# A change to a kernel

A Trainium2 kernel in raw Bass. Each change is traced through the code before it is run; then its result is given, and at the end why.

## The inputs

From the reference program:

~~~python
D_MODEL = 1024
BATCH = 1
SEQ = 256
DEPTH = 1
ATTN_HEAD_DIM = 64
ATTN_HEADS = D_MODEL // ATTN_HEAD_DIM
ATTN_KV_HEADS = ATTN_HEADS // 4
ATTN_GROUP = ATTN_HEADS // ATTN_KV_HEADS
WINDOW = 128
MLSTM_HEADS = 8
MLSTM_V_DIM = D_MODEL // MLSTM_HEADS
MLSTM_QK_DIM = MLSTM_V_DIM // 2
MLSTM_CHUNK = 64
CONV_WIDTH = 4
GATE_SOFTCAP = 15.0
D_FF = ((8 * D_MODEL // 3 + 127) // 128) * 128
FFN_RESIDUAL_WEIGHT = 0.5
NORM_EPS = 1e-6
SZ_AQ = ATTN_HEADS * ATTN_HEAD_DIM
SZ_AK = ATTN_KV_HEADS * ATTN_HEAD_DIM
SZ_AV = ATTN_KV_HEADS * ATTN_HEAD_DIM
SZ_MQ = MLSTM_HEADS * MLSTM_QK_DIM
SZ_MK = MLSTM_HEADS * MLSTM_QK_DIM
SZ_MV = MLSTM_HEADS * MLSTM_V_DIM
SZ_MO = MLSTM_HEADS * MLSTM_V_DIM
SZ_MI = MLSTM_HEADS
SZ_MF = MLSTM_HEADS
SZ_GATES = 2 * D_MODEL
F_OFFSET = SPLIT_POINTS[7]
IN_WIDTH = SPLIT_POINTS[8] + SZ_GATES
MEM_TOKENS = 256
EPS = 1e-6
GLA_HEADS = 4
GLA_DK = 64
GLA_DV = 128
GLA_GATE_RANK = 16
GLA_GATE_NORM = 16.0
GLA_CHUNK = 64
MLA_HEADS = 8
MLA_V = 64
def setup_inputs(seed=0):
    out = dict(first_inputs(seed))
    for name, value in second_inputs(seed + 1).items():
        if name != "x":
            out[name + "_2"] = value
    return out
def setup_inputs(seed=0):
    import zlib
    import numpy as np
    out = dict(_drawn_inputs(seed))
    spreads = {}
    factors = {'attn_sinks': 7.427,
     'mlstm_head_norm': 2.941,
     'norm_mix_2': 3.087,
     'gla_gate_b_2': 2.87,
     'gla_out_norm_2': 7.546,
     'mla_q_a_norm_2': 8.0,
     'mla_kv_a_norm_2': 8.0,
     'mla_q_norm_2': 8.0,
     'mla_k_norm_2': 8.0,
     'norm_xa_2': 8.0,
     'norm_mem_2': 8.0,
     'xa_q_norm_2': 8.0,
     'xa_k_norm_2': 8.0,
     'norm_ffn_2': 13.47,
     'ffn_conv_b_2': 18.749}
    for name, (base, spread) in spreads.items():
        noise = np.random.default_rng([zlib.crc32(name.encode()), seed]).standard_normal(out[name].shape)
        drawn = base * np.exp(spread * noise) if base else spread * noise
        out[name] = __import__('jax').numpy.asarray(drawn.astype(out[name].dtype))
    for name, factor in factors.items():
        out[name] = (out[name] * factor).astype(out[name].dtype)
    return out
~~~

## The kernel

This version passes the check below. Parts that the changes do not touch are left out, as marked.

~~~python
import numpy as np
import concourse.bass as bass
from concourse import mybir
from contextlib import ExitStack
P = 128
T = 256
TB = T // P
D = 1024
DC = D // P
FF = 2816
FC = FF // P
FP = FC // 2
SLAB = 11 * 256
VEC_LOADS, SMALL_LOADS = 27, 12
EPS = 1e-6
NEG = -1.0e30
C_ID, C_ONE = 0, 128
C_PREV, C_OWN, C_ZERO, C_OWN2 = 256, 384, 512, 768
C_RESET, C_GLA, C_HOT = 896, 1152, 1280
C_INV, C_EPS = 1344, 1360
C_ALL = 1361
V_FFN1, V_MIX, V_FFN2, V_FINAL, V_MIX2, V_XA, V_MEM, V_FFN3 = 0, 8, 16, 24, 32, 40, 48, 56
V_BQ, V_BK, V_BMQK, V_BMO, V_BG = 64, 72, 74, 82, 90
V_HEAD, V_GATEB, V_GLA, V_QA, V_KVA, V_XQ, V_XK, V_MLAQ, V_MLAK = 106, 114, 116, 117, 119, 120, 121, 122, 123
# ... lines 25 to 28 left out
I_AQ, I_AK, I_AV, I_MQK, I_MV, I_MO, I_MI, I_G = 0, 1024, 1280, 1536, 2560, 3584, 4608, 4624
# ... lines 30 to 48 left out
    for kind, signals, each, stages in kinds:
        for sig, n in zip(signals, each):
# ... lines 51 to 68 left out
        for sig, n in order:
# ... lines 70 to 73 left out
MIX = 20
# ... lines 75 to 90 left out
def build(nc, A, consts, out):
    f32, f32r, i32 = mybir.dt.float32, mybir.dt.float32r, mybir.dt.int32
    ALU, ACT = mybir.AluOpType, mybir.ActivationFunctionType
    MUL, ADD, SUB, MAX, MIN = ALU.mult, ALU.add, ALU.subtract, ALU.max, ALU.min
    SLAB0, ACC0, SLABS = first_numbers()
    ctx = ExitStack()
    with ctx:
        def sb(name, shape, dt=f32, scope=ctx):
            return scope.enter_context(nc.sbuf_tensor(name, shape, dt))
        sems = {}
        def S(name):
            name = SHARED.get(name, (name, 0))[0]
            if name not in sems:
                sems[name] = ctx.enter_context(nc.semaphore("s_" + name))
            return sems[name]
        def signal(name, count):
            return S(name), SHARED.get(name, (name, 0))[1] + count
# ... lines 108 to 110 left out
        xT = sb("xT", [P, DC, T])
        xn = sb("xn", [P, DC, T])
        sq = sb("sq", [P, 4, 512])
        cst = sb("cst", [P, C_ALL])
        vec = sb("vec", [P, 256])
        std = sb("std", [P, 512])
        rstd = sb("rstd", [P, 512])
        bav = sb("bav", [P, 256])
        with ExitStack() as sc:
            bmv = sb("bmv", [P, 1024], scope=sc)
        with ExitStack() as sc:
# ... lines 122 to 133 stand in the diff
        stmp = sb("stmp", [P, 2, 512])
        vv = sb("vv", [P, 4])
        root = sb("root", [P, 4])
        rcol = sb("rcol", [P, 4])
# ... lines 138 to 166 left out
        alf = sb("alf", [P, TB, 8])
# ... lines 168 to 173 stand in the diff
        rxk = sb("rxk", [P, 2, 4])
# ... lines 175 to 180 left out
        ah = sb("ah", [P, DC, T], f32r)
        al = sb("al", [P, DC, T], f32r)
        with ExitStack() as sc:
            xraw = sb("xraw", [P, TB, D], scope=sc)
        with ExitStack() as sc:
            sigo = sb("sigo", [P, 8, T], scope=sc)
# ... lines 187 to 218 stand in the diff
            hh = sb("hh", [P, FC, T], f32r, scope=sc)
# ... lines 220 to 258 left out
        L = [ctx.enter_context(nc.psum_tensor(f"acc{i}", [P, 512], f32)) for i in range(2)]
        Q = [ctx.enter_context(nc.psum_tensor(f"part{i}", [P, 512], f32)) for i in range(6)]
# ... lines 261 to 270 stand in the diff
            return t[:, 2 * j:2 * j + 2, :].rearrange("p c t -> p (c t)")
        def rpair(t, j):
            return t[:, :, :].rearrange("p c t -> p (c t)")[:, bass.ds(j * 512, 512)]
        def f(ap):
            return ap.bitcast(f32)
# ... lines 276 to 285 stand in the diff
            return ap.rearrange("p (h a) -> p h a", a=1).broadcast_to([P, ap.shape[1], n])
        factor = rstd[:, 0:T].rearrange("p (a t) -> p a t", a=1).broadcast_to([P, 2, T])
# ... lines 288 to 291 left out
        def slab_used(eng, s, i=0, half=1):
            eng.wait_ge(*signal("w_used", 2 * s + half + 1 + 4 * i))
        def acc_freed(eng, n, i=0):
            eng.wait_ge(*signal(f"acc_free{n % 2}", n // 2 + 1 + i))
# ... lines 296 to 326 left out
        def split_hi(act, s, i=0, only=None):
            if s >= SLABS:
                return
            loaded(act, s, i)
            slot = s % 2
            if s in EXTRA:
                slab_used(act, s - 2)
                todo = parts(EXTRA[s], wh, slot)
                for n, (d, r) in enumerate(todo):
                    ins = nc.scalar.activation(d, r, ACT.Copy)
                ins.then_inc(S("w_hi"), 2)
                return
            nk, nw = shape_of(s)
            for half, (a, b) in enumerate(halves(nk)):
                if only is not None and half != only:
                    continue
                if s >= 2:
                    slab_used(act, s - 2, i, half if shape_of(s - 2) == (nk, nw) and s - 2 not in EXTRA else 1)
                nc.scalar.activation(wh[:, slot, a * nw:b * nw], raw[:, slot, a * nw:b * nw],
                                     ACT.Copy).then_inc(S("w_hi"), 1)
        def split_lo(dve, s, i=0, only=None):
            if s >= SLABS:
                return
            slot = s % 2
            if s in EXTRA:
                dve.wait_ge(*signal("w_hi", 2 * s + 2))
                for (d, r), (h, _) in zip(parts(EXTRA[s], wl, slot), parts(EXTRA[s], wh, slot)):
                    ins = nc.vector.tensor_tensor(d, r, f(h), SUB)
                ins.then_inc(S("w_lo"), 2)
                return
            nk, nw = shape_of(s)
            for half, (a, b) in enumerate(halves(nk)):
                if only is not None and half != only:
                    continue
                dve.wait_ge(*signal("w_hi", 2 * s + half + 1 + 4 * i))
                nc.vector.tensor_tensor(wl[:, slot, a * nw:b * nw], raw[:, slot, a * nw:b * nw],
                                        f(wh[:, slot, a * nw:b * nw]), SUB).then_inc(S("w_lo"), 1)
        block = ctx.enter_context(nc.Block())
        @block.sync
        def _(sp):
# ... lines 367 to 370 left out
            def load(s, i, src, kind=None):
                if s >= 2:
                    sp.wait_ge(*signal("w_lo", 2 * s - 2 + 4 * i))
                nk, nw = shape_of(s)
                if kind == "pe":
                    d = raw[:, s % 2, 0:8 * 160].rearrange("p (k c) -> p k c", k=8)
                elif kind == "uq":
                    d = raw[:, s % 2, 0:1536].rearrange("p (k c) -> p k c", k=2)
                elif kind == "ukv":
                    d = raw[:, s % 2, 0:1024]
                else:
                    d = raw[:, s % 2, 0:nk * nw].rearrange("p (k c) -> p k c", k=nk)
                sp.dma_start(d, src).then_inc(S(f"raw{s % 2}"), 16)
            def many(name, w, first):
                s0, count = SLAB0[name], dict((n, c) for n, c, _ in STAGES)[name]
                def body(i):
                    for r in range(2):
                        load(s0 + r, i, w[:, :, bass.ds(first + i * 512 + r * 256, 256)])
                if count > 2:
                    with sp.Fori(0, count // 2) as i:
                        body(i)
                else:
                    body(0)
# ... lines 394 to 417 left out
            def feed_forward(up, down, gate_w, up_w, down_w):
# ... lines 419 to 421 left out
                if s0 == 0:
                    load(0, 0, g[:, :, 0:256])
                    load(1, 0, u[:, :, 0:256])
                    sp.dma_start(cst[:, 256:C_ALL], consts[:, 256:C_ALL]).then_inc(S("consts"), 16)
                    gains_and_biases()
                with sp.Fori(1 if s0 == 0 else 0, FP) as i:
                    for r, w in ((0, g), (1, u)):
                        sp.wait_ge(*signal("w_lo", 2 * (s0 + r) - 2 + 4 * i))
                        d = raw[:, (s0 + r) % 2, 0:2048].rearrange("p (k c) -> p k c", k=8)
                        sp.dma_start(d, w[:, :, bass.ds(i * 256, 256)]).then_inc(S(f"raw{(s0 + r) % 2}"), 16)
                d = down_w.rearrange("(k p) c -> p k c", p=P)
                s0 = SLAB0[down]
                with sp.Fori(0, 4) as i:
                    for r in range(2):
                        load(s0 + r, i, d[:, 11 * r:11 * r + 11, bass.ds(i * 256, 256)])
            feed_forward("f1u", "f1d", A["ffn1_w_gate"][0], A["ffn1_w_up"][0], A["ffn1_w_down"][0])
# ... lines 438 to 450 stand in the diff
            load(s0, 0, win2[:, :, J_CKV:J_CKV + 160], "pe")
            load(s0 + 1, 0, win2[:, :, J_CQ:J_CQ + 256])
# ... lines 453 to 469 left out
        def _(pe):
            mm = nc.tensor.matmul
            def normed_input(st):
                return lambda k: k % 2 == 0 and pe.wait_ge(*signal(st + "_lo", k // 2 + 1))
# ... lines 474 to 559 left out
            def attention(st, units, scores, prob, probT, values, outputs):
# ... lines 561 to 578 left out
                def do_outputs(u):
# ... lines 580 to 582 left out
                    bank = Q[4 + u % 2]
                    for lo, hi, o0, hs in outputs:
                        for b in range(units[u]):
# ... lines 586 to 588 left out
                            ins = mm(bank[lo:hi, o0:o0 + P * len(hs)], v, x, start=b == 0 and o0 == 0,
# ... lines 590 to 612 stand in the diff
            pe.wait_ge(*signal("x_in", 16))
            def transpose_in(src, st, banks=Q[0:4]):
# ... lines 615 to 637 left out
            product(s, 0, 8, n, ah, al)
            open_acc(n + 1)
# ... lines 640 to 657 stand in the diff
                return (aq[p0:p0 + 64, hd // 2, blk * P:(blk + 1) * P],
                        akd[p0:p0 + 64, g, 0:(blk + 1) * P])
            at_scores, at_transposes, at_outputs = attention(
# ... lines 661 to 675 stand in the diff
            for m in range(MIX):
                u, odd = divmod(m, 2)
# ... lines 678 to 734 stand in the diff
            def memory_in(q, r):
# ... lines 736 to 739 left out
            def key_sums():
                pe.wait_ge(*signal("la_sq", 1))
                for b in range(TB):
                    mm(Q[1][:, b:b + 1], sq[:, 2, b * P:(b + 1) * P], ones[:, 0:1], start=b == 0, stop=True,
                       skip_group_check=True)
# ... lines 745 to 1021 left out
        def _(act):
# ... lines 1023 to 1126 left out
            win = A["w_in"][0].rearrange("(k p) c -> p k c", p=P)
# ... lines 1128 to 1150 left out
            feed_forward("f1u", "f1d", "n1", then=sines,
                         part=lambda j: norm_part("n2", V_MIX, from_accs("f1d"), j))
            stage_loop("wq", 4, None, st="n2")
            stage_loop("wkv", 2, None)
            def sigmoid(m):
                name, v, dst, k = ("wmo", V_BMO, sigo, m - 8) if m < 12 else ("wg", V_BG, gate, m - 12)
                acc_freed(act, ACC0[name] + k)
                for half in range(2):
# ... lines 1159 to 1164 stand in the diff
                u, odd = divmod(m, 2)
                split_hi(act, s_mix + m + 1)
# ... lines 1167 to 1169 left out
                    sigmoid(m - 1)
# ... lines 1171 to 1218 stand in the diff
                act.wait_ge(*signal("mg", k + 1))
                A_(pairs(ch, k), mgs[:, :], ACT.Copy).then_inc(S("mg_hi"), 1)
# ... lines 1221 to 1440 left out
            for j in range(2):
                act.wait_ge(*signal("xo_T", 2))
                A_(pairs(mh, j), Q[2 + j][:, :], ACT.Copy).then_inc(S("xo_hi"), 1)
            updating("xo", lambda j: norm_part("n8", V_FFN3, from_accs("xo"), j))
            feed_forward("f3u", "f3d", "n8", conv=True)
            for k in range(2):
                act.wait_ge(*signal("res_ps", 2 * k + 1))
                A_(res[:, k, 0:512], Q[2 * k][:, :], ACT.Copy).then_inc(S("resa"), 1)
        @block.vector
        def _(dve):
            V = nc.vector
            steps = [0]
            def link(ins, n=1):
# ... lines 1454 to 1463 stand in the diff
                    ins = V.scalar_tensor_tensor(xl[:, c, :], src[:, c, :], col(g + c), f(xh[:, c, :]), MUL, SUB)
# ... lines 1465 to 1482 left out
            def lows(st, src, xh, xl, n, j0=0):
                for j in range(n):
                    dve.wait_ge(*signal(st + "_hi", j + 1))
                    V.tensor_tensor(pairs(xl, j0 + j), pairs(src, j0 + j), f(pairs(xh, j0 + j)), SUB)\
                        .then_inc(S(st + "_lo"), 1)
# ... lines 1488 to 1558 left out
            def attention(st, units, prob, scale, mask, yout, sink=None):
# ... lines 1560 to 1583 left out
                def leave(u):
# ... lines 1585 to 1592 stand in the diff
                dve.wait_ge(*signal("x_ps", j + 1))
                V.tensor_copy(pairs(xT, j), Q[j][:, :]).then_inc(S("x_ok"), 1)
# ... lines 1595 to 1598 left out
            def narrow_inputs():
                dve.wait_ge(*signal("vec_ps", 1))
                V.tensor_copy(vec[:, 8:VEC0], Q[4][:, 8:VEC0])
                link(V.tensor_copy(vec[:, P:P + VEC1], Q[4][:, P:P + VEC1]))
# ... lines 1603 to 1610 stand in the diff
                V.tensor_scalar(nsink[:, 0:16], nsink[:, 0:16], -1.0, None, MUL)
# ... lines 1612 to 1676 left out
            conv_in = with_bias("wmqk", lambda k: pad[:, 2 * k:2 * k + 2, 3:T + 3], V_BMQK)
# ... lines 1678 to 1686 stand in the diff
                if m >= 10:
                    dve.wait_ge(*signal("sig", m - 9))
                scaled_out(name, k, two_t(stmp[:, k % 2, :]))
            def conv(c):
                part = std[:, (c % 2) * T:(c % 2 + 1) * T]
# ... lines 1692 to 1699 left out
            def m_gates():
                dve.wait_ge(*signal("m_e", 2))
                link(V.tensor_tensor_scan(Gc[:, :], cst[0:8, C_ONE:C_ONE + 1].broadcast_to([8, T]), lse[:, :], 0.0, MUL, ADD))
                V.scalar_tensor_tensor(ai[:, :], ti[:, 0:T], 15.0, Gc[:, :], MUL, ADD).then_inc(S("m_a"), 1)
                dve.wait_ge(*signal("m_a", 1))
                V.tensor_tensor_scan(Mx[:, :], cst[0:8, C_ONE:C_ONE + 1].broadcast_to([8, T]), ai[:, :], 0.0, MUL, MAX)\
# ... lines 1706 to 1718 stand in the diff
                if not odd and u < 8:
# ... lines 1720 to 1728 stand in the diff
                if not odd and 1 <= u <= 8:
                    leave(u - 1)
                if m == 0:
                    dve.wait_ge(*signal("pad0", 1))
# ... lines 1733 to 1737 left out
                    for_sigmoid(m)
# ... lines 1739 to 1799 stand in the diff
            for k in range(4):
# ... lines 1801 to 1803 left out
                V.tensor_tensor(mgb[:, :], L[n % 2][:, :], pairs(gate, 4 + k), MUL).then_inc(free_sem(n), 1)
                acc_freed(dve, n)
                V.tensor_tensor(mgs[:, :], mgb[:, :], pairs(gate, k), ADD).then_inc(S("mg"), 1)
                dve.wait_ge(*signal("mg_hi", k + 1))
                V.tensor_tensor(pairs(cl, k), mgs[:, :], f(pairs(ch, k)), SUB).then_inc(S("mg_lo"), 1)
# ... lines 1809 to 2122 left out
        def _(pool):
            G = nc.gpsimd
            def norm_pairs(st):
                for j in range(1, 4):
# ... lines 2127 to 2129 left out
                    G.tensor_tensor(sq[:, 0, :], sq[:, 0, :], sq[:, j, :], ADD).then_inc(S(st + "_ps"), 1)
                    if st == "n5":
                        if j > 1:
                            pool.wait_ge(*signal("n5_ps2", j - 1))
                        G.tensor_tensor(pairs(xn, 0), pairs(xn, 0), pairs(xn, j), ADD).then_inc(S("n5_ps2"), 1)
            def feed_forward(up):
                with pool.Fori(0, FP) as i:
                    pool.wait_ge(*signal(up + "_si", i + 1))
                    G.tensor_tensor(two_t(sil[:, :]), two_t(sil[:, :]), factor, MUL).then_inc(S(up + "_sr"), 1)
            norm_pairs("n1")
            feed_forward("f1u")
# ... lines 2141 to 2152 stand in the diff
            feed_forward("f2u")
            norm_pairs("n5")
            pool.wait_ge(*signal("n5_ss", 1))
            G.memset(att[:, :, :], 0.0).then_inc(S("att0"), 1)
# ... lines 2157 to 2160 left out
            G.memset(gpad[:, :, 0:2], 0.0).then_inc(S("gpad0"), 1)
            feed_forward("f3u")
def kernel(**inputs):
# ... lines 2164 to 2167 left out
    for name, a in inputs.items():
        a = np.ascontiguousarray(a)
        arrays[f"in_{name}"] = a
        A[name] = nc.dram_tensor(f"in_{name}", a.shape, mybir.dt.from_np(a.dtype), kind="ExternalInput").ap()
# ... lines 2172 to 2178 left out
~~~

## The check

Each version is built for the chip and then run in the instruction-level simulator with its race detector on. The run must end, and the outputs must be finite and agree with the reference within bounds. A version can fail by a data race, a semaphore race, a deadlock, NaN or inf, wrong values, a read of memory that it has not written, or a refusal by the build. The simulator fills memory that was never written with NaN and refuses most reads of bytes that still belong to an earlier tile.

## Change 1, to the kernel above

~~~diff
--- before.py
+++ after.py
@@ -122,12 +122,10 @@
             xkt = sb("xkt", [P, 2, 512], scope=sc)
         with ExitStack() as sc:
             stt_ = sb("stt_", [P, 3, 2, P], scope=sc)
-        keep = ctx.enter_context(ExitStack())
-        rh = sb("rh", [8, 512], f32r, scope=keep)
-        rl = sb("rl", [8, 512], f32r, scope=keep)
-        idr = sb("idr", [8, 8], f32r)
+        w1 = sb("w1", [P, 8, P])
         nsink = sb("nsink", [P, 32])
         wif = sb("wif", [P, DC, 16])
+        wifw = sb("wifw", [P, DC, 40])
         walr = sb("walr", [P, DC, 16])
         w2g = sb("w2g", [16, 256])
         bif = sb("bif", [8, 4])
@@ -168,6 +166,8 @@
         bet = sb("bet", [P, TB, 8])
         ssq = sb("ssq", [P, TB, 8])
         nF = sb("nF", [P, TB, 8])
+        dcol = sb("dcol", [P, TB, 8])
+        ssm = sb("ssm", [P, TB, 8])
         gss = sb("gss", [P, TB, 4])
         grs = sb("grs", [P, TB, 4])
         xss = sb("xss", [P, 2, 4])
@@ -187,32 +187,31 @@
             gate = sb("gate", [P, 16, T], scope=sc)
             with ExitStack() as s2:
                 aq = sb("aq", [P, 8, T], scope=s2)
-                mv = sb("mv", [P, TB, D], scope=s2)
-                akd = sb("akd", [P, 4, T], scope=s2)
-                av = sb("av", [P, TB, 256], scope=s2)
-                pad = sb("pad", [P, 8, T + 3], scope=s2)
-                gtok = sb("gtok", [P, TB, 16], scope=s2)
-                acol = sb("acol", [P, TB, 8], scope=s2)
-                ti = sb("ti", [8, 512], scope=s2)
-                lse = sb("lse", [8, T], scope=s2)
-                Gc = sb("Gc", [8, T], scope=s2)
-                ai = sb("ai", [8, T], scope=s2)
-                Mx = sb("Mx", [8, T], scope=s2)
-                gm = sb("gm", [8, T], scope=s2)
-                en = sb("en", [8, T], scope=s2)
-                rden = sb("rden", [8, T], scope=s2)
                 with ExitStack() as s3:
                     prob1 = sb("prob1", [P, 2, 4, T], scope=s3)
+                    mv = sb("mv", [P, TB, 8, P + 1], scope=s3)
                     probT1 = sb("probT1", [P, 2, 512], scope=s3)
-                with ExitStack() as s3:
-                    wm = sb("wm", [P, 8, 384], scope=s3)
+                    akd = sb("akd", [P, 4, T], scope=s3)
+                    av = sb("av", [P, TB, 256], scope=s3)
+                    pad = sb("pad", [P, 8, T + 3], scope=s3)
+                    cols = sb("cols", [P, 2, TB, 8], scope=s3)
+                    ecol = sb("ecol", [P, TB, 8], scope=s3)
+                    ti = sb("ti", [8, 512], scope=s3)
+                    lse = sb("lse", [8, T], scope=s3)
+                    Gc = sb("Gc", [8, T], scope=s3)
+                    ai = sb("ai", [8, T], scope=s3)
+                    Mx = sb("Mx", [8, T], scope=s3)
+                    gm = sb("gm", [8, T], scope=s3)
             with ExitStack() as s2:
+                el = sb("el", [P, DC, T], f32r, scope=s2)
+                eh = sb("eh", [P, DC, T], f32r, scope=s2)
                 bh = sb("bh", [P, DC, T], f32r, scope=s2)
                 bl = sb("bl", [P, DC, T], f32r, scope=s2)
+                mgb = sb("mgb", [P, 512], scope=s2)
+                mgs = sb("mgs", [P, 512], scope=s2)
+            with ExitStack() as s2:
                 ch = sb("ch", [P, DC, T], f32r, scope=s2)
                 cl = sb("cl", [P, DC, T], f32r, scope=s2)
-                mgb = sb("mgb", [P, 512], scope=s2)
-                mgs = sb("mgs", [P, 512], scope=s2)
         mo = sb("mo", [P, DC, T], f32r)
         mlo = sb("mlo", [P, DC, T], f32r)
         with ExitStack() as sc:
@@ -261,10 +260,6 @@
         ident = cst[:, C_ID:C_ID + P]
         ones = cst[:, C_ONE:C_ONE + P]
         eps = cst[:, C_EPS:C_EPS + 1]
-        def sel(h):
-            return idr[0:8, h:h + 1].broadcast_to([8, P])
-        def hot(h, rows=P):
-            return cst[0:rows, C_HOT + h * 8:C_HOT + (h + 1) * 8]
         def col(n, lo=0, hi=P):
             return vec[lo:hi, n:n + 1]
         def pairs(t, j):
@@ -276,10 +271,18 @@
         def two_t(ap):
             return ap.rearrange("p (c t) -> p c t", c=2)
         qk = pad[:, :, 3:T + 3]
+        w0 = xn
+        mtok = sq[:, :, :].rearrange("p a t -> p (a t)").rearrange("p (b f) -> p b f", b=TB)
+        rows = nc.dram_tensor("rows", (1, 8 * T), f32, kind="Internal").ap()
+        M_HEADS = ((0, 1, 2), (3, 4, 5), (6, 7))
+        M_BANKS = ((Q[2], Q[3]), (Q[4], Q[5]), (Q[0], Q[1]))
         alr = kr[0:16, :]
         ytok = xn[:, :, :].rearrange("p c t -> p (c t)").rearrange("p (b f) -> p b f", b=TB)
         qsq = xn[:, :, :].rearrange("p (j c) t -> p j (c t)", c=2)
         qd, ki, ke = gq, two_t(cum[:, :]), two_t(zg[:, :])
+        def numer(g, b):
+            n = len(M_HEADS[g])
+            return M_BANKS[g][b][:, 0:n * (P + 1)].rearrange("p (h e) -> p h e", h=n)
         def by_head(ap, n):
             return ap.rearrange("p (h e) -> p h e", h=n)
         def across(ap, n):
@@ -438,13 +441,19 @@
             many("wq", win, I_AQ)
             many("wkv", win, I_AK)
             many("wmqk", win, I_MQK)
-            many("wmv", win, I_MV)
+            for k in range(4):
+                if k == 3:
+                    sp.wait_ge(*signal("m_M", 1))
+                    sp.dma_start(rows[0].rearrange("(h t) -> h t", h=8), Mx[:, :]).then_inc(S("rows_out"), 16)
+                load(SLAB0["wmv"] + k, 0, win[:, :, I_MV + k * 256:I_MV + (k + 1) * 256])
+            sp.wait_ge(*signal("rows_out", 16))
+            sp.dma_start(w0[:, :, :].rearrange("p c t -> p (c t)"), rows.broadcast_to([P, 8 * T])).then_inc(S("rows_in"), 16)
             many("wmo", win, I_MO)
             many("wg", win, I_G)
             many("pa", A["w_proj_attn"][0].rearrange("(k p) c -> p k c", p=P), 0)
             many("pm", A["w_proj_mlstm"][0].rearrange("(k p) c -> p k c", p=P), 0)
             many("wo", A["w_out"][0].rearrange("(k p) c -> p k c", p=P), 0)
-            sp.wait_ge(*signal("m_num", 8))
+            sp.wait_ge(*signal("m_num", 3))
             sp.dma_start(memraw[:, :, :], A["mem_2"][0].rearrange("(b p) c -> p b c", p=P)).then_inc(S("mem_in"), 16)
             feed_forward("f2u", "f2d", A["ffn2_w_gate"][0], A["ffn2_w_up"][0], A["ffn2_w_down"][0])
             s0 = SLAB0["w2"]
@@ -590,23 +599,6 @@
                                      stop=b == units[u] - 1, skip_group_check=True)
                     ins.then_inc(S(st + "_pv"), 1)
                 return do_scores, do_transposes, do_outputs
-            def head_sums(st, x, heads, bank, o0, first, rows=P):
-                for j in range(heads // 2):
-                    pe.wait_ge(*signal(st + "_hs", j + 1))
-                    for c in range(2):
-                        h = 2 * j + c
-                        ins = mm(bank[0:8, o0:o0 + T], hot(h, rows), x[0:rows, j, c * T:(c + 1) * T],
-                                 start=first and h == 0, stop=h == heads - 1, skip_group_check=True)
-                ins.then_inc(S(st + "_ss"), 1)
-            def spread(st, o0, heads, banks, wait):
-                for j in range(heads // 2):
-                    wait(j)
-                    for c in range(2):
-                        h = 2 * j + c
-                        for x in (rh, rl):
-                            ins = mm(banks[j % len(banks)][:, c * T:(c + 1) * T], sel(h), x[0:8, o0:o0 + T],
-                                     start=c == 0 and x is rh, stop=c == 1 and x is rl, skip_group_check=True)
-                    ins.then_inc(S(st + "_sp"), 1)
             pe.wait_ge(*signal("ident", 16))
             pe.wait_ge(*signal("g1_in", 16))
             nc.tensor.transpose(Q[4][:, 0:8], g1raw[0:8, :], cst[0:8, C_ID:C_ID + 8]).then_inc(S("g1_ps"), 1)
@@ -640,18 +632,9 @@
             product(s + 1, 0, 8, n + 1, ah, al, tokens=True)
             def if_products():
                 pe.wait_ge(*signal("narrow", 1))
-                for b in range(TB):
-                    for k in range(DC):
-                        ins = mm(Q[5][:, b * 16:(b + 1) * 16], xT[:, k, b * P:(b + 1) * P], wif[:, k, :],
-                                 start=k == 0 and b == 0, stop=k == DC - 1, skip_group_check=True)
+                for k in range(DC):
+                    ins = mm(Q[5][0:40, 0:T], wifw[:, k, :], xT[:, k, :], start=k == 0, stop=k == DC - 1)
                 ins.then_inc(S("if_ps"), 1)
-            def if_transposes():
-                pe.wait_ge(*signal("if_tok", 1))
-                for g in range(2):
-                    for b in range(TB):
-                        ins = nc.tensor.transpose(Q[4][0:8, g * T + b * P:g * T + (b + 1) * P],
-                                                  gtok[:, b, g * 8:(g + 1) * 8], ident)
-                ins.then_inc(S("if_T"), 1)
             def a_scores(u, h):
                 g, blk = u // 2, u % 2
                 p0, hd = 64 * (h % 2), 4 * g + h
@@ -661,15 +644,50 @@
                 "at", [1, 2] * 4, a_scores, prob1, probT1,
                 lambda u, b, h: av[:, b, (u // 2) * 64:(u // 2 + 1) * 64],
                 [(0, 64, 0, [0, 2]), (64, P, 0, [1, 3])])
-            def m_spread():
-                pe.wait_ge(*signal("m_M", 1))
+            def m_columns():
+                pe.wait_ge(*signal("m_gm", 1))
+                for n, row in enumerate((ai, gm)):
+                    for b in range(TB):
+                        o = 256 + (n * TB + b) * 8
+                        ins = nc.tensor.transpose(Q[5][:, o:o + 8], row[0:8, b * P:(b + 1) * P], cst[0:8, C_ID:C_ID + 8])
+                ins.then_inc(S("m_col"), 1)
+            def m_scores(h):
+                p0 = 64 * (h % 2)
+                bank = Q[h % 6]
+                for b in range(TB):
+                    ks = qk[p0:p0 + 64, 4 + h // 2, b * P:(b + 1) * P]
+                    qs = qk[p0:p0 + 64, h // 2, b * P:T]
+                    ins = mm(bank[:, b * 256:b * 256 + T - b * P], ks, qs, start=b == 0, stop=True, skip_group_check=True)
+                ins.then_inc(S("m_qkT"), 1)
+            def m_scores_first():
+                pe.wait_ge(*signal("m_qk", 1))
+                pe.wait_ge(*signal("at_mx", 32))
+                pe.wait_ge(*signal("at_pt", 8))
                 pe.wait_ge(*signal("at_yo", 8))
-                for b in range(TB):
-                    ins = nc.tensor.transpose(Q[5][:, b * 8:(b + 1) * 8], ai[0:8, b * P:(b + 1) * P], cst[0:8, C_ID:C_ID + 8])
-                ins.then_inc(S("m_acol"), 1)
-                pe.wait_ge(*signal("at_pt", 8))
-                pe.wait_ge(*signal("m_Mr", 1))
-                spread("mm", 0, 8, Q[0:4], lambda j: None)
+                for h in range(6):
+                    m_scores(h)
+            def m_scores_last():
+                pe.wait_ge(*signal("m_S", 2))
+                for h in (6, 7):
+                    m_scores(h)
+            def m_numerators(g):
+                if g == 0:
+                    pe.wait_ge(*signal("pad0", 1))
+                pe.wait_ge(*signal("m_S", (4, 6, 8)[g]))
+                for n, h in enumerate(M_HEADS[g]):
+                    first, second = numer(g, 0)[:, n, :], numer(g, 1)[:, n, :]
+                    mm(first, w0[:, h, 0:P], mv[:, 0, h, :], start=n == 0, stop=True, skip_group_check=True)
+                    mm(second, w0[:, h, P:T], mv[:, 0, h, :], start=n == 0, stop=False, skip_group_check=True)
+                    ins = mm(second, w1[:, h, :], mv[:, 1, h, :], start=False, stop=True, skip_group_check=True)
+                ins.then_inc(S("m_num"), 1)
+            def mlstm_hooks(m):
+                u, odd = divmod(m, 2)
+                if odd and u < 8:
+                    return lambda k: k == 4 and at_transposes(u)
+                return {6: lambda k: k == 6 and m_columns(),
+                        17: lambda k: k == 4 and m_scores_first(),
+                        18: lambda k: (k == 3 and m_scores_last(), k == 6 and m_numerators(0)),
+                        19: lambda k: (k == 2 and m_numerators(1), k == 5 and m_numerators(2))}.get(m)
             s, n = SLAB0["wmqk"], ACC0["wmqk"]
             pe.wait_ge(*signal("keys", 1))
             acc_freed(pe, ACC0["wkv"] + 1)
@@ -678,57 +696,30 @@
                 if not odd and u < 8:
                     at_scores(u)
                 if not odd and 1 <= u <= 8:
-                    if u == 1:
-                        pe.wait_ge(*signal("if_use", 1))
+                    if u == 2:
+                        pe.wait_ge(*signal("if_tok", 1))
+                    if u == 4:
+                        pe.wait_ge(*signal("m_colr", 1))
                     at_outputs(u - 1)
                 if m == 0:
                     if_products()
                 open_acc(n + m)
-                product(s + m, 0, 8, n + m, ah, al, tokens=4 <= m < 8,
-                        before=(lambda k: k == 4 and at_transposes(u)) if odd and u < 8 else None)
-                if m == 0:
-                    if_transposes()
-                elif m == 17:
-                    m_spread()
-            def m_scores(h):
-                p0 = 64 * (h % 2)
-                pe.wait_ge(*signal("m_qk", 1))
-                if h < 4:
-                    pe.wait_ge(*signal("m_D", 4 * (h + 1)))
-                else:
-                    pe.wait_ge(*signal("m_S", h - 3))
-                bank = Q[h % 4]
-                for b in range(TB):
-                    ks = qk[p0:p0 + 64, 4 + h // 2, b * P:(b + 1) * P]
-                    qs = qk[p0:p0 + 64, h // 2, b * P:T]
-                    ins = mm(bank[:, b * 256:b * 256 + T - b * P], ks, qs, start=b == 0, stop=True, skip_group_check=True)
-                ins.then_inc(S("m_qkT"), 1)
-            def m_numerators(h):
-                pe.wait_ge(*signal("m_S", max(h + 1, h // 2 + 5)))
-                bank = Q[h // 2]
-                for b in range(TB):
-                    sc_ = wm[:, h, b * 256:b * 256 + T - b * P]
-                    ins = mm(bank[:, (h % 2) * T + b * P:(h % 2) * T + T], mv[:, b, h * P:(h + 1) * P], sc_,
-                             start=b == 0 and h % 2 == 0, stop=b == 1, skip_group_check=True)
-                    if h == 0 and b == 0:
-                        pe.wait_ge(*signal("m_acolr", 1))
-                    den = mm(Q[5][0:8, b * P:T], hot(h), sc_, start=h == 0 and b == 0, stop=h == 7 and b == 1,
-                             skip_group_check=True)
-                den.then_inc(S("m_num"), 1)
+                product(s + m, 0, 8, n + m, ah, al, tokens=4 <= m < 8, before=mlstm_hooks(m))
             def attention_projection(k):
                 open_acc(ACC0["pa"] + k)
-                product(SLAB0["pa"] + k, 0, 8, ACC0["pa"] + k, ah, al, before=normed_input("at") if k == 0 else None)
-            for h in range(4):
-                m_scores(h)
+                product(SLAB0["pa"] + k, 0, 8, ACC0["pa"] + k, eh, el, before=normed_input("at") if k == 0 else None)
+            def m_transposes():
+                pe.wait_ge(*signal("m_y", 3))
+                for j in range(4):
+                    for c in range(2):
+                        for b in range(TB):
+                            o, h = (c * TB + b) * P, 2 * j + c
+                            ins = nc.tensor.transpose(Q[j][:, o:o + P], mtok[:, b, h * P:(h + 1) * P], ident)
+                    ins.then_inc(S("mo_T"), 1)
             attention_projection(0)
-            for h in range(4, 8):
-                m_scores(h)
-            for h in range(8):
-                m_numerators(h)
             attention_projection(1)
-            head_sums("m", sq, 8, Q[4], 0, True)
+            m_transposes()
             attention_projection(2)
-            spread("mf", 0, 8, Q[0:4], lambda j: pe.wait_ge(*signal("m_r", 1)))
             attention_projection(3)
             by_pairs("pm", "mo", bh, bl)
             by_pairs("wo", "mg", ch, cl)
@@ -1159,6 +1150,18 @@
                     c = 2 * k + half
                     ins = A_(dst[:, c, :], stmp[:, k % 2, half * T:(half + 1) * T], ACT.Sigmoid, bias=col(v + c))
                 ins.then_inc(S("sig"), 1)
+            def m_weights(g):
+                act.wait_ge(*signal("m_D", g + 1))
+                v = w0[:, 4 * g:4 * g + 4, :]
+                A_(v, v, ACT.Exp, scale=-1.0)
+                v = w1[:, 4 * g:4 * g + 4, :]
+                A_(v, v, ACT.Exp, scale=-1.0).then_inc(S("m_w"), 1)
+            def m_squares(g):
+                act.wait_ge(*signal("m_num", g + 1))
+                h0, n = M_HEADS[g][0], len(M_HEADS[g])
+                for b in range(TB):
+                    ins = A_(by_head(mtok[:, b, h0 * P:(h0 + n) * P], n), numer(g, b)[:, :, 0:P], ACT.Square)
+                ins.then_inc(S("m_sq"), 1)
             exps, transposed = attention("at", [1, 2] * 4, prob1, probT1, sinks=True)
             s_mix = SLAB0["wmqk"]
             for m in range(MIX):
@@ -1171,48 +1174,43 @@
                 if odd and u < 8:
                     transposed(u)
                 if m == 1:
-                    act.wait_ge(*signal("if_T", 1))
+                    act.wait_ge(*signal("if_tok", 1))
                     act.wait_ge(*signal("if_b", 1))
-                    A_(ti[:, 0:T], Q[4][0:8, 0:T], ACT.Tanh, bias=bif[:, 2:3], scale=1.0 / 15)
-                    A_(ti[:, T:512], Q[4][0:8, T:512], ACT.Tanh, bias=bif[:, 3:4], scale=1.0 / 15).then_inc(S("if_use"), 1)
+                    A_(ti[:, 0:T], ti[:, 0:T], ACT.Tanh, bias=bif[:, 2:3], scale=1.0 / 15)
+                    A_(ti[:, T:512], ti[:, T:512], ACT.Tanh, bias=bif[:, 3:4], scale=1.0 / 15).then_inc(S("if_use"), 1)
                     act.wait_ge(*signal("if_use", 1))
                     A_(lse[:, :], ti[:, T:512], ACT.Exp, scale=-15.0).then_inc(S("m_e"), 1)
                     act.wait_ge(*signal("m_e", 1))
                     A_(lse[:, :], lse[:, :], ACT.Ln, bias=1.0).then_inc(S("m_e"), 1)
-                elif m == 17:
+                elif m == 8:
+                    act.wait_ge(*signal("m_colr", 1))
+                    A_(ecol[:, :, :], cols[:, 1, :, :], ACT.Exp).then_inc(S("m_en"), 1)
+                elif m in (12, 14):
+                    m_weights(m // 2 - 6)
+                elif m == 16:
                     act.wait_ge(*signal("conv", 32))
                     for j in range(4):
                         ins = A_(qk[:, 2 * j:2 * j + 2, :], qk[:, 2 * j:2 * j + 2, :], ACT.Silu)
                     ins.then_inc(S("m_qk"), 1)
-                elif m == 18:
-                    act.wait_ge(*signal("m_gm", 1))
-                    A_(en[:, :], gm[:, :], ACT.Exp).then_inc(S("m_en"), 1)
-            def m_weights(j):
-                act.wait_ge(*signal("m_D", 4 * j + 4))
-                v = wm[:, 2 * j:2 * j + 2, :]
-                A_(v, v, ACT.Exp, scale=-1.0).then_inc(S("m_w"), 1)
-            m_weights(0)
-            m_weights(1)
-            slab_used(act, s_mix + MIX - 1)
-            for j in range(4):
-                act.wait_ge(*signal("at_yo", 2 * j + 2))
-                A_(pairs(ah, j), pairs(aq, j), ACT.Copy).then_inc(S("at_hi"), 1)
-            m_weights(2)
-            m_weights(3)
+                elif m == 17:
+                    act.wait_ge(*signal("at_yo", 8))
+                    for j in range(4):
+                        A_(pairs(eh, j), pairs(aq, j), ACT.Copy).then_inc(S("at_hi"), 1)
+                elif m == 19:
+                    m_squares(0)
+            m_squares(1)
             sigmoid(MIX - 1)
             s = SLAB0["pa"]
             split_hi(act, s + 1)
+            m_squares(2)
+            act.wait_ge(*signal("m_v", 1))
+            A_(ssm[:, :, :], ssm[:, :, :], ACT.Sqrt, scale=1.0 / P).then_inc(S("m_sd"), 1)
             split_hi(act, s + 2)
-            for j in range(4):
-                act.wait_ge(*signal("m_nu", j + 1))
-                A_(sq[:, j, :], pairs(xn, j), ACT.Square).then_inc(S("m_hs"), 1)
             split_hi(act, s + 3)
-            act.wait_ge(*signal("m_v", 1))
-            A_(gm[:, :], gm[:, :], ACT.Sqrt, bias=eps[0:8, :]).then_inc(S("m_sd"), 1)
-            split_hi(act, s + 4)
             for j in range(4):
                 act.wait_ge(*signal("mo_y", j + 1))
                 A_(pairs(bh, j), pairs(xn, j), ACT.Copy).then_inc(S("mo_hi"), 1)
+            split_hi(act, s + 4)
             s = SLAB0["pm"]
             for k in range(4):
                 split_hi(act, s + k + 1)
@@ -1454,10 +1452,6 @@
                 ins.then_inc(S("dve_step"), 1)
                 steps[0] += 1
                 dve.wait_ge(*signal("dve_step", steps[0]))
-            def row_parts(r, sig, o0=0):
-                n = r.shape[1]
-                link(V.tensor_copy(rh[:, o0:o0 + n], r))
-                V.tensor_tensor(rl[:, o0:o0 + n], r, f(rh[:, o0:o0 + n]), SUB).then_inc(S(sig), 1)
             def norm_low(st, g, j, src=xT, xh=ah, xl=al):
                 dve.wait_ge(*signal(st + "_hi", j + 1))
                 for c in (2 * j, 2 * j + 1):
@@ -1585,8 +1579,6 @@
                     dve.wait_ge(*signal(st + "_pv", u + 1))
                     yout(u, Q[4 + u % 2]).then_inc(S(st + "_yo"), 1)
                 return maxima, divide, leave
-            dve.wait_ge(*signal("ident", 16))
-            V.tensor_copy(idr[:, :], cst[0:8, C_ID:C_ID + 8]).then_inc(S("idr"), 1)
             dve.wait_ge(*signal("g1_ps", 1))
             V.tensor_copy(vec[:, 0:8], Q[4][:, 0:8]).then_inc(S("g1_ok"), 1)
             for j in range(4):
@@ -1603,8 +1595,10 @@
                 V.tensor_scalar(vec[:, V_FIN32:V_FIN32 + 8], vec[:, V_FINAL:V_FINAL + 8], 1.0 / 32, None, MUL)
                 link(V.tensor_tensor(vec[:, V_MIX2:V_MIX2 + 8], vec[:, V_MIX2:V_MIX2 + 8], vec[:, V_FINAL:V_FINAL + 8], MUL))
                 dve.wait_ge(*signal("small_in", 16 * SMALL_LOADS))
-                gc = vec[:, V_MIX:V_MIX + 8].rearrange("p (c a) -> p c a", a=1).broadcast_to([P, 8, 16])
-                V.tensor_tensor(wif[:, :, :], wif[:, :, :], gc, MUL).then_inc(S("narrow"), 1)
+                gc = vec[:, V_MIX:V_MIX + 8].rearrange("p (c a) -> p c a", a=1).broadcast_to([P, 8, 8])
+                V.memset(wifw[:, :, 8:32], 0.0)
+                V.tensor_tensor(wifw[:, :, 0:8], wif[:, :, 0:8], gc, MUL)
+                V.tensor_tensor(wifw[:, :, 32:40], wif[:, :, 8:16], gc, MUL).then_inc(S("narrow"), 1)
                 V.tensor_copy(gk1[0:64, :], col(V_MLAK, 0, 64))
                 V.memset(gk1[64:96, :], 1.0)
                 V.tensor_scalar(bif[:, 2:4], bif[:, 0:2], 1.0 / 15, None, MUL).then_inc(S("if_b"), 1)
@@ -1678,9 +1672,9 @@
             def values_out(k):
                 slab_used(dve, SLAB0["wmv"] + k)
                 for b in range(TB):
-                    ins = V.scalar_tensor_tensor(mv[:, b, k * 256:(k + 1) * 256],
-                                                 L[(ACC0["wmv"] + k) % 2][:, b * 256:(b + 1) * 256],
-                                                 rcol[:, b:b + 1], bmv[:, k * 256:(k + 1) * 256], MUL, ADD)
+                    ins = V.scalar_tensor_tensor(mv[:, b, 2 * k:2 * k + 2, 0:P],
+                                                 by_head(L[(ACC0["wmv"] + k) % 2][:, b * 256:(b + 1) * 256], 2),
+                                                 rcol[:, b:b + 1], by_head(bmv[:, k * 256:(k + 1) * 256], 2), MUL, ADD)
                 ins.then_inc(free_sem(ACC0["wmv"] + k), 1)
             def for_sigmoid(m):
                 name, k = ("wmo", m - 8) if m < 12 else ("wg", m - 12)
@@ -1706,13 +1700,59 @@
                     .then_inc(S("m_M"), 1)
                 dve.wait_ge(*signal("m_M", 1))
                 V.tensor_tensor(gm[:, :], Gc[:, :], Mx[:, :], SUB).then_inc(S("m_gm"), 1)
-            def m_exponents(heads):
-                for h in heads:
-                    dve.wait_ge(*signal("mm_sp", h // 2 + 1))
+            def m_exponents(part):
+                if part == 0:
+                    dve.wait_ge(*signal("rows_in", 16))
+                    acc_freed(dve, ACC0["wmv"] + 3)
+                    for h in range(8):
+                        a = cols[:, 0, 1, h:h + 1]
+                        ins = V.tensor_scalar(w1[:, h, :], w0[:, h, P:T], a, a, MAX, SUB)
+                    ins.then_inc(S("m_D1"), 1)
+                    return
+                dve.wait_ge(*signal("m_D1", 1))
+                for h in range(4 * part - 4, 4 * part):
+                    a = cols[:, 0, 0, h:h + 1]
+                    ins = V.tensor_scalar(w0[:, h, :], w0[:, h, :], a, a, MAX, SUB)
+                ins.then_inc(S("m_D"), 1)
+            def m_weighted(h):
+                dve.wait_ge(*signal("m_qkT", h + 1))
+                dve.wait_ge(*signal("m_mask", h // 4 + 1))
+                V.scalar_tensor_tensor(w0[:, h, :], Q[h % 6][:, 0:T], 0.125, w0[:, h, :], MUL, MUL)
+                V.scalar_tensor_tensor(w1[:, h, :], Q[h % 6][:, T:T + P], 0.125, w1[:, h, :], MUL, MUL).then_inc(S("m_S"), 1)
+            def m_sums(g):
+                h0, n = M_HEADS[g][0], len(M_HEADS[g])
+                heads = slice(h0, h0 + n)
+                dve.wait_ge(*signal("m_num", g + 1))
+                if g == 0:
+                    dve.wait_ge(*signal("m_en", 1))
+                for b in range(TB):
+                    den = numer(g, b)[:, :, P]
+                    ins = V.scalar_tensor_tensor(dcol[:, b, heads], den, -1.0, ecol[:, b, heads], MUL, MAX)
+                link(ins)
+                for b in range(TB):
+                    ins = V.tensor_tensor(dcol[:, b, heads], dcol[:, b, heads], numer(g, b)[:, :, P], MAX)
+                link(ins)
+                dve.wait_ge(*signal("m_sq", g + 1))
+                for b in range(TB):
+                    ins = V.tensor_reduce(ssm[:, b, heads], by_head(mtok[:, b, h0 * P:(h0 + n) * P], n),
+                                          axis=mybir.AxisListType.X, op=ADD)
+                link(ins)
+            def m_normed():
+                dve.wait_ge(*signal("m_sd", 1))
+                link(V.reciprocal(ssm[:, :, :], ssm[:, :, :]))
+                for g, heads in enumerate(M_HEADS):
+                    h0, n = heads[0], len(heads)
                     for b in range(TB):
-                        a = acol[:, b, h:h + 1]
-                        V.tensor_scalar(wm[:, h, b * 256:b * 256 + T - b * P], Q[h // 2][:, (h % 2) * T + b * P:(h % 2) * T + T],
-                                        a, a, MAX, SUB).then_inc(S("m_D"), 1)
+                        ins = V.tensor_tensor(by_head(mtok[:, b, h0 * P:(h0 + n) * P], n), numer(g, b)[:, :, 0:P],
+                                              across(ssm[:, b, h0:h0 + n], P), MUL)
+                    ins.then_inc(S("m_y"), 1)
+            def m_gated():
+                for j in range(4):
+                    dve.wait_ge(*signal("mo_T", j + 1))
+                    for c in range(2):
+                        h = 2 * j + c
+                        ins = V.scalar_tensor_tensor(xn[:, h, :], Q[j][:, c * T:(c + 1) * T], col(V_HEAD + h), sigo[:, h, :], MUL, MUL)
+                    ins.then_inc(S("mo_y"), 1)
             s_mix = SLAB0["wmqk"]
             for m in range(MIX):
                 u, odd = divmod(m, 2)
@@ -1720,9 +1760,8 @@
                     maxima(u)
                 if m == 0:
                     dve.wait_ge(*signal("if_ps", 1))
-                    for b in range(TB):
-                        ins = V.tensor_scalar(gtok[:, b, :], Q[5][:, b * 16:(b + 1) * 16], rcol[:, b:b + 1], None, MUL)
-                    ins.then_inc(S("if_tok"), 1)
+                    V.tensor_tensor(ti[:, 0:T], Q[5][0:8, 0:T], rstd[0:8, 0:T], MUL)
+                    V.tensor_tensor(ti[:, T:512], Q[5][32:40, 0:T], rstd[32:40, 0:T], MUL).then_inc(S("if_tok"), 1)
                 split_lo(dve, s_mix + m + 1)
                 if not odd and u < 8:
                     divide(u)
@@ -1739,61 +1778,42 @@
                 if m == 3:
                     m_gates()
                     dve.wait_ge(*signal("biased", 8))
+                elif m == 6:
+                    dve.wait_ge(*signal("m_col", 1))
+                    V.tensor_copy(cols[:, :, :, :].rearrange("p n b h -> p (n b h)"), Q[5][:, 256:288]).then_inc(S("m_colr"), 1)
+                    dve.wait_ge(*signal("m_colr", 1))
                 elif 8 <= m < 16:
                     conv(m - 8)
-                    if m == 8:
-                        row_parts(Mx[:, :], "m_Mr")
+                    if m in (9, 11, 13):
+                        m_exponents((m - 9) // 2)
+                elif m == 17:
+                    for h in range(6):
+                        m_weighted(h)
                 elif m == 18:
-                    dve.wait_ge(*signal("m_acol", 1))
-                    V.tensor_copy(acol[:, :, :].rearrange("p b h -> p (b h)"), Q[5][:, 0:16]).then_inc(S("m_acolr"), 1)
-                    dve.wait_ge(*signal("m_acolr", 1))
-                    m_exponents(range(0, 4))
+                    lows("at", aq, eh, el, 4)
+                    for h in (6, 7):
+                        m_weighted(h)
                 elif m == 19:
-                    m_exponents(range(4, 8))
-            def m_weighted(h):
-                dve.wait_ge(*signal("m_qkT", h + 1))
-                dve.wait_ge(*signal("m_mask", h // 2 + 1))
-                V.scalar_tensor_tensor(wm[:, h, :], Q[h % 4][:, 0:384], 0.125, wm[:, h, :], MUL, MUL)\
-                    .then_inc(S("m_S"), 1)
+                    m_sums(0)
             def attention_out(k):
                 slab_used(dve, SLAB0["pa"] + k)
                 V.tensor_tensor(pairs(gate, k), L[(ACC0["pa"] + k) % 2][:, :], pairs(gate, k), MUL)\
                     .then_inc(free_sem(ACC0["pa"] + k), 1)
-            lows("at", aq, ah, al, 4)
-            for h in range(4):
-                m_weighted(h)
+            m_sums(1)
+            split_lo(dve, SLAB0["pa"] + 1)
+            m_sums(2)
+            link(V.scalar_tensor_tensor(dcol[:, :, :], dcol[:, :, :], P * EPS, dcol[:, :, :], MUL, MUL))
+            V.tensor_tensor(ssm[:, :, :], ssm[:, :, :], dcol[:, :, :], ADD).then_inc(S("m_v"), 1)
+            m_normed()
             dve.wait_ge(*signal("sig", 12))
-            split_lo(dve, SLAB0["pa"] + 1)
             attention_out(0)
-            for h in range(4, 8):
-                m_weighted(h)
-            for j in range(4):
-                dve.wait_ge(*signal("m_num", 2 * j + 2))
-                V.tensor_copy(pairs(xn, j), Q[j][:, :]).then_inc(S("m_nu"), 1)
             split_lo(dve, SLAB0["pa"] + 2)
-            dve.wait_ge(*signal("m_num", 8))
-            dve.wait_ge(*signal("m_en", 1))
-            link(V.scalar_tensor_tensor(rden[:, :], Q[5][0:8, 0:T], -1.0, en[:, :], MUL, MAX))
-            link(V.tensor_tensor(rden[:, :], rden[:, :], Q[5][0:8, 0:T], MAX))
-            link(V.reciprocal(rden[:, :], rden[:, :]))
-            link(V.tensor_tensor(gm[:, :], rden[:, :], rden[:, :], MUL))
             attention_out(1)
-            dve.wait_ge(*signal("m_ss", 1))
-            V.scalar_tensor_tensor(gm[:, :], Q[4][0:8, 0:T], 1.0 / P, gm[:, :], MUL, MUL).then_inc(S("m_v"), 1)
             split_lo(dve, SLAB0["pa"] + 3)
-            dve.wait_ge(*signal("m_sd", 1))
-            link(V.reciprocal(en[:, :], gm[:, :]))
-            link(V.tensor_tensor(rden[:, :], rden[:, :], en[:, :], MUL))
-            row_parts(rden[:, :], "m_r")
+            m_gated()
+            lows("mo", xn, bh, bl, 4)
             attention_out(2)
-            for j in range(4):
-                dve.wait_ge(*signal("mf_sp", j + 1))
-                link(V.tensor_tensor(pairs(xn, j), Q[j][:, :], pairs(xn, j), MUL))
-                for h in (2 * j, 2 * j + 1):
-                    ins = V.scalar_tensor_tensor(xn[:, h, :], xn[:, h, :], col(V_HEAD + h), sigo[:, h, :], MUL, MUL)
-                ins.then_inc(S("mo_y"), 1)
             split_lo(dve, SLAB0["pm"])
-            lows("mo", xn, bh, bl, 4)
             attention_out(3)
             acc_freed(dve, ACC0["pa"] + 2)
             acc_freed(dve, ACC0["pa"] + 3)
@@ -2141,12 +2161,13 @@
             norm_pairs("n2")
             pool.wait_ge(*signal("n2_ps", 3))
             pool.wait_ge(*signal("n2_ss", 1))
+            G.memset(mv[:, :, :, P:P + 1], 1.0)
             G.memset(pad[:, :, 0:3], 0.0).then_inc(S("pad0"), 1)
-            for j in range(4):
-                pool.wait_ge(*signal("m_w", j + 1))
-                for c in (0, 256):
-                    v = wm[:, 2 * j:2 * j + 2, c:c + P]
-                    ins = G.affine_select(out=v, in_=v, pattern=[[0, 2], [1, P]], compare_op=ALU.is_ge, fill=0.0,
+            for g in range(2):
+                pool.wait_ge(*signal("m_w", g + 1))
+                for w in (w0, w1):
+                    v = w[:, 4 * g:4 * g + 4, 0:P]
+                    ins = G.affine_select(out=v, in_=v, pattern=[[0, 4], [1, P]], compare_op=ALU.is_ge, fill=0.0,
                                           base=0, channel_multiplier=-1)
                 ins.then_inc(S("m_mask"), 1)
             norm_pairs("n3")
~~~

### Trace

1. The diff, in order.
 - SBUF list: `rh`, `rl`, `idr`, `keep` go; `w1`, `wifw`, `dcol`, `ssm` come.
 - `mv` becomes `[P, TB, 8, P + 1]`. It, `akd`, `av`, `pad` and the row buffers move into `s3` beside `prob1`. `wm`, `gtok`, `acol`, `en`, `rden` go; `cols`, `ecol` come. `el`, `eh` lead the next scope; `ch`, `cl` get their own.
 - Aliases: `w0 = xn`, `mtok` over `sq`, DRAM `rows`, `numer` on Q0..Q5.
 - SP: `wmv` unrolled, `rows_out`/`rows_in`, `m_num` 8 to 3.
 - PE: `if_products` to 40 columns; `m_columns`, scores and numerators as hooks; `m_transposes`.
 - ACT: `m_weights`, `m_squares`, `eh` copies, Sqrt on `ssm`.
 - DVE: `ti`, `cols`, exponents, weights, sums, normed, gated.
 - Pool: memset of the `mv` ones column, two mask groups.

2. Gate rows. `wifw` columns 0:8 and 32:40 get the scaled weights and 8:32 get zero, all before `narrow`. The matmul writes Q5[0:40, 0:256]. DVE reads Q5[0:8] with rstd[0:8], then Q5[32:40] with rstd[32:40]. One input is PSUM and one SBUF, and the start partitions agree; the output starts at 0. ACT waits `if_tok` before Tanh in place. Q5 is next written by `at_outputs(1)`, at u == 2, behind `if_tok`. Closed.

3. Row broadcast. DVE makes `Mx` at m = 3 and signals `m_M`. SP has issued wmv 0..2 (slabs of m = 4..6) and waits `m_M` before slab 7, so no cycle arises. The store of `Mx[8,256]` raises `rows_out`; SP waits 16, then loads `rows` into all partitions of `w0`. The Trainium skill says only the full 16 means the data landed, and both waits use 16. DVE waits `rows_in` at m = 9. No printed line uses `xn` between the norm and that load; the hidden conv lines cannot be judged.

4. Columns. PE at m = 6, k = 6 transposes `ai` and `gm` into Q5[:, 256:288]. Could DVE still be reading Q5 for `leave(1)`? That runs at DVE m = 4, and slab 6 needs `split_lo` issued at DVE m = 5, later on the same queue. The next Q5 writer is `at_outputs(3)` at u = 4, behind `m_colr`. Column order (n*2+b)*8+h matches `cols[p,n,b,h]`. Closed.

5. Weights. At m = 9, `w1[:,h,:]` = max(M, a1) − a1 from `w0[:,h,P:T]`. At m = 11 and 13 `w0` is rewritten in place for heads 0–3 and 4–7, after `m_D1`. ACT at m = 12 and 14 waits `m_D` 1 and 2, and the earlier `w1` writes precede through that same DVE wait. Pool waits `m_w` g+1, then keeps t ≥ s in the first 128 columns of `w0` and all of `w1`. DVE waits `m_mask` h//4+1. Every wait has its increment.

6. Scores. At m = 17, k = 4 PE waits `m_qk` (ACT m = 16), `at_mx` 32, `at_pt` 8, `at_yo` 8 (DVE m = 16); heads 0..5 go to Q0..Q5. `at_yo` 8 covers Q4 and Q5. DVE at m = 17 weights heads 0..5. Heads 6 and 7 reuse Q0 and Q1 after `m_S` 2. Closed.

7. Numerators. Group 0 writes Q2, Q3 after `m_S` 4; group 1 Q4, Q5 after 6; group 2 Q0, Q1 after 8. Each bank holds at most 3 × 129 = 387 fp32, within 512. `start` is true only at n = 0 in each bank, so later heads' first writes find their bits clear and overwrite, and the `w1` product then adds. That is the Trainium skill's first idiom for a shared bank. The ones column comes from Pool before `pad0`, which PE waits for; `values_out` writes 0:P only.

8. Deadlock near the end. PE product 18 stops at k = 3 for `m_S` 2 and at k = 6 for 4; both come from DVE m = 17, which needs only product 17. Product 19 at k = 5 needs `m_S` 8 from DVE m = 18, which needs product 18 and `m_qkT` 8, issued at k = 3. DVE m = 19 waits `m_sq` 1 from ACT m = 19, which needs `m_num` 1. Afterwards DVE takes `m_sums(1)`, pa+1, `m_sums(2)`, `m_v`, `m_normed` (`m_sd`), the wait for `sig` 12, `attention_out(0)`, pa+2, `attention_out(1)`, pa+3, `m_gated`. ACT takes squares 1, `sigmoid(MIX - 1)`, pa+1, squares 2, `m_sd`, pa+2, pa+3, `mo_hi`, pm. PE transposes after pa1 on `m_y` 3. No cycle.

9. Aliases by byte from the scope start. `aq` is 0–8192 and `el` the same; `lows` subtracts pair by pair exactly in place. `eh` at 8192 covers `prob1`, written after `at_yo` 8, when transposes and outputs are finished. `bh` covers `mv`[0:8192], written after `mo_y`, which follows `m_num` 3. `bl` covers the `mv` tail, `probT1` and most of `akd`. `mgb` and `mgs` reach `av` and `pad`, dead after the scores. `ch`, `cl` cover `el`, `eh`, written after `mg`, which follows the pm products and hence all pa products on PE. `bh`, `bl` begin at 16384, clear of both.

10. `memraw`: does `m_num` 3 let it overwrite `ecol`, which `m_sums(2)` still reads? SP arrives after the wo loads, which wait on `w_lo` of slabs that DVE splits after those sums. Whatever its hidden address, that order holds.

11. Arithmetic. `dcol` = max(|den|, exp(gm)), and `ssm` = Σnum² + 128·EPS·dcol². Its sqrt(/128) inverted times num equals the old num/den normalised with eps. `gm` ≤ 15 since M ≥ 15·ti + G, so the squares stay finite. Transposes place (c*2+b)*128, and `m_gated` reads c*T. Values agree.

12. ACT and DVE on one bank. `m_squares(g)` reads numer[:, :, 0:P] and `m_sums(g)` reads column P of the same banks, both after `m_num` g+1 and unordered with each other. The Trainium skill counts such overlap as a collision on silicon even for two reads. Neither access writes, so no stored value depends on their order and a data-race rule over conflicting bytes is not met. Whether the simulator flags two readers of a bank is not shown. The risk remains. The later writes to those banks wait `m_y` 3.

13. Space. Outside the scope: +4096 +1280 +128, −4096 −32, about 1.4 KiB up. Inside `s2`, the loss of `en`, `rden`, `gtok`, `acol` outweighs the additions. The total cannot be formed. Whether hidden lines still name `keep` or `rh` cannot be told.

14. Weighing: no printed wait lacks its signal, no bank or alias is overwritten early, and the arithmetic matches. The riskiest access is the paired ACT and DVE read of the numerator banks; the next writer of those banks is held by `pe.wait_ge(*signal("m_y", 3))`. A pass is forecast, with a bank conflict as the leading alternative.

Verdict before the run: it passes the check (chance of passing: 71 in 100).

### Result

The version failed with a data race.

~~~text
PsumBankConflict: PSUM bank conflict (core 0): DVE READ(part2) and the earlier Activation READ(part2) both use PSUM bank 4, partitions 0-31, and nothing orders them: the earlier instruction is Activation instruction #271 and engine DVE is only synchronized with Activation instructions through #268.
Prior Instruction I-6965 : ACT Activation wait:S[s_m_num]>=1 out=[dt.float32@sq_set:[[2048, 128], [1, 384]]] in=[dt.float32@part2_set:[[512, 128], [129, 3], [1, 128]], 0, 1, 0] func=ActivationFunctionType.Square 
Current Instruction I-8394 : DVE TensorScalarPtr wait:S[s_m_en]>=1 out=[dt.float32@dcol_set:[[16, 128], [1, 3]]] in=[dt.float32@part2_set+128:[[512, 128], [129, 3]], -1, dt.float32@ecol_set:[[16, 128], [1, 3]]] op0=AluOpType.mult reverse0=False op1=AluOpType.max reverse1=False apply_transpose=False is_tensor_scalar_addr=False is_scalar_tensor_tensor=True is_tensor_tensor_scan=False negate_second_output=False 
~~~

## Trying a fix

Step 12 found it: Activation #271 is `m_squares(0)` reading part2, which is Q[2], bank 4, and the DVE read at part2+128 is `den` in `m_sums(0)`. DVE, synchronized only through #268, needs `m_sq` before `den`; groups 1 and 2 share that function.

~~~diff
--- before.py
+++ after.py
@@ -1724,4 +1724,5 @@
                 heads = slice(h0, h0 + n)
                 dve.wait_ge(*signal("m_num", g + 1))
+                dve.wait_ge(*signal("m_sq", g + 1))
                 if g == 0:
                     dve.wait_ge(*signal("m_en", 1))
@@ -1733,5 +1734,4 @@
                     ins = V.tensor_tensor(dcol[:, b, heads], dcol[:, b, heads], numer(g, b)[:, :, P], MAX)
                 link(ins)
-                dve.wait_ge(*signal("m_sq", g + 1))
                 for b in range(TB):
                     ins = V.tensor_reduce(ssm[:, b, heads], by_head(mtok[:, b, h0 * P:(h0 + n) * P], n),
~~~

Each `m_sq` increment follows both squares of its group on ACT, so every `den` read in all three groups now comes after them. The wait only moves earlier inside `m_sums`; DVE gives ACT no signal between the two places, so no new deadlock arises, and no count or byte changes. `m_normed` already waits for `m_sd`. The remaining risk is a fault in the tail or in left-out lines that this conflict hid. A pass is likelier than not. Chance of passing: 77 in 100.

The patched version passed the check.

The run confirms that waiting for `m_sq` before the `dcol` passes cures the fault for all three groups, with no deadlock and no further fault that the check finds; the patched version was not run on a chip. The patch gives up the overlap that change 1 left possible between those passes and the Squares, which was the fault itself. `m_sums` still waits `m_num`, now redundant behind `m_sq`. No other place needs mending.

## Why change 1 failed

The rule that decides the case is in the Trainium skill's PSUM page: two engines on one bank and quadrant need an order between them, reads against reads included, and disjoint columns do not help.

Before the change DVE copied the numerators to `xn`, and ACT squared that SBUF copy behind `m_nu`, so ACT did not read the numerators from PSUM.

A chip would be exposed too: the skill measured ScalarE-read with VectorE-read overlap raising `PSUM_COLLISION`, with colliding reads mostly returning wrong data. Whether these two short streams overlap in a given execution was not run.

The trace in hindsight. Step 12 found the exact pair and cited the skill's rule, then dismissed it: "Neither access writes, so no stored value depends on their order and a data-race rule over conflicting bytes is not met." That replaced a rule by bank and quadrant with one by conflicting bytes. The check as printed does not say how it treats two readers of a bank, as step 12 noted, but the skill's rule already required an order between them. "No stored value depends on their order" is also false on silicon, where colliding reads mostly get wrong data that is then stored.

Step 8 listed that DVE waits `m_sq` without setting it against the two passes over `numer` before it. Its order of events at m = 19 holds with that wait moved earlier, as the patched version shows. Step 14's protecting line, `pe.wait_ge(*signal("m_y", 3))`, guards later PE writes, not this pair.

Step 13's figures add up to 1,376 bytes, which is about 1.3 KiB and not 1.4; nothing turns on it.

To carry over. When a change lets ACT and DVE both access one quadrant of a PSUM bank, look for waits that order the one's accesses against the other's, even if both only read and the columns are disjoint. A PE signal that both wait for does not order them.
